# A change to a kernel

A Trainium2 kernel in raw Bass. Each change is traced through the code before it is run; then its result is given, and at the end why.

## The inputs

From the reference program:

~~~python
D_MODEL = 2048
BATCH = 1
SEQ = 256
DEPTH = 1
DEC_BATCH = 8
DEC_SEQ = 1
PAST_LEN = 2048
PAGE_SIZE = 128
CONV_WIDTH = D_MODEL // 2
RET_WIDTH = D_MODEL - CONV_WIDTH
RET_HEADS = 8
RET_HEAD_DIM = RET_WIDTH // RET_HEADS
CONV_K = 3
RET_CHUNK = 128
ROPE_BASE = 10000.0
IN_WIDTH = 3 * CONV_WIDTH + 4 * RET_WIDTH
PEER_HEADS = 8
PEER_NKEYS = 128
PEER_N = PEER_NKEYS * PEER_NKEYS
PEER_QDIM = 256
PEER_HALF = PEER_QDIM // 2
PEER_TOPK = 16
PEER_TOKEN_BLOCK = 128
EPS = 1e-6
GN_EPS = 1e-5
kernel_name = "hymba_conv_retention_peer_step"
_drawn_inputs = setup_inputs
def setup_inputs(seed: int = 0) -> dict:
    key = jax.random.key(seed)
    ks = jax.random.split(key, 16)
    f32 = jnp.float32
    nrm = lambda k, s, sc: jax.random.normal(k, s, f32) * sc
    return {
        'x_prompt': nrm(ks[0], (BATCH, SEQ, D_MODEL), 1.0),
        'x_sample': nrm(ks[1], (DEC_BATCH, DEC_SEQ, D_MODEL), 1.0),
        'state_conv': nrm(ks[2], (DEPTH, DEC_BATCH, CONV_K - 1, CONV_WIDTH), 1.0),
        'state_ret': nrm(ks[3], (DEPTH, DEC_BATCH, RET_HEADS, RET_HEAD_DIM, RET_HEAD_DIM), 1.0),
        'norm_mix_g': 1.0 + nrm(ks[4], (DEPTH, D_MODEL), 0.02),
        'w_in': nrm(ks[5], (DEPTH, D_MODEL, IN_WIDTH), D_MODEL ** -0.5),
        'conv_w': nrm(ks[6], (DEPTH, CONV_K, CONV_WIDTH), CONV_K ** -0.5),
        'ret_gn_g': 1.0 + nrm(ks[7], (DEPTH, RET_WIDTH), 0.02),
        'ret_gn_b': nrm(ks[8], (DEPTH, RET_WIDTH), 0.02),
        'w_out': nrm(ks[9], (DEPTH, D_MODEL, D_MODEL), D_MODEL ** -0.5),
        'norm_ffn_g': 1.0 + nrm(ks[10], (DEPTH, D_MODEL), 0.02),
        'peer_w_q': nrm(ks[11], (DEPTH, D_MODEL, PEER_HEADS * PEER_QDIM), D_MODEL ** -0.5),
        'peer_sub_keys': nrm(ks[12], (DEPTH, PEER_HEADS, 2, PEER_NKEYS, PEER_HALF), PEER_HALF ** -0.5),
        'peer_u': nrm(ks[13], (DEPTH, PEER_N, D_MODEL), D_MODEL ** -0.5),
        'peer_v': nrm(ks[14], (DEPTH, PEER_N, D_MODEL), PEER_HEADS ** -0.5),
        'norm_final_g': 1.0 + nrm(ks[15], (D_MODEL,), 0.02),
    }
def setup_inputs(seed=0):
    import zlib
    import numpy as np
    out = dict(_drawn_inputs(seed))
    spreads = {}
    factors = {'ret_gn_g': 11.877, 'ret_gn_b': 12.096, 'norm_final_g': 20.664, 'norm_ffn_g': 12.939}
    for name, (base, spread) in spreads.items():
        noise = np.random.default_rng([zlib.crc32(name.encode()), seed]).standard_normal(out[name].shape)
        drawn = base * np.exp(spread * noise) if base else spread * noise
        out[name] = __import__('jax').numpy.asarray(drawn.astype(out[name].dtype))
    for name, factor in factors.items():
        out[name] = (out[name] * factor).astype(out[name].dtype)
    return out
~~~

## The kernel

This version passes the check below. Parts that the changes do not touch are left out, as marked.

~~~python
from contextlib import ExitStack, contextmanager
import numpy as np
import concourse.bass as bass
from concourse import mybir
F32 = mybir.dt.float32
F32R = mybir.dt.float32r
U32 = mybir.dt.uint32
BF16 = mybir.dt.bfloat16
ALU = mybir.AluOpType
ACT = mybir.ActivationFunctionType
AX = mybir.AxisListType
P = 128
D = 2048
NPROMPT, NSAMPLE = 256, 8
T = NPROMPT + NSAMPLE
# ... lines 16 to 19 left out
NK, TOPK = 128, 16
# ... lines 21 to 23 left out
HALF = 8
# ... lines 25 to 30 left out
GROUPS = NK // GROUP
SPAN = 64
GB = 8
BATCHES = T // GB
STAGED = 3
# ... lines 36 to 38 left out
PARTS = 3
LEAD = 7
# ... lines 41 to 61 left out
ROUTE_AT = 32
ROUTE = ((LEAD + 1) * GROUP - ROUTE_AT) * T
# ... lines 64 to 85 left out
TOK = ((0, 128), (128, 128), (256, 8))
# ... lines 87 to 133 left out
    def did(self, ins):
        ins.then_inc(self.sem, 1)
        self.k += 1
# ... lines 137 to 146 left out
def build(nc, halves, xT, conv_state, ret_state, norm_mix, conv_w, gn_g, gn_b, norm_ffn, keysT, norm_fin,
          consts, out_yT, out_conv, out_pret, out_sret):
    with ExitStack() as ctx:
# ... lines 150 to 155 left out
        wlo = sb("wlo", [P, RING, HALF, P], F32R)
        xhi = sb("xhi", [P, CH, T], F32R)
        xlo = sb("xlo", [P, CH, T], F32R)
        acc = sb("acc", [P, CH, T])
        keep = sb("keep", [P, KEEP])
        gains = sb("gains", [P, 3, CH])
        stats = sb("stats", [P, 3, T])
        meansq, rstd, newton = stats[:, 0], stats[:, 1], stats[:, 2]
        total = newton
        i1T = sb("i1T", [P, T, 2], BF16)
        i2T = sb("i2T", [P, T, 2], BF16)
        gate_parts = stats[:].rearrange("p a t -> p (a t)").bitcast(BF16)\
            .rearrange("p (n t d) -> p n t d", n=PARTS, d=2)
        iota16 = sb("iota16", [P, NK], BF16)
        pair = sb("pair", [P, 2, T])
        warm = sb("warm", [P, 4])
        r_tok = sb("r_tok", [P, 3])
        mix = ExitStack()
        xghi = sb("xghi", [P, CH, T], F32R, mix)
        xglo = sb("xglo", [P, CH, T], F32R, mix)
        tables = sb("tables", [P, NCONST - KEEP], F32, mix)
        vT = sb("vT", [P, T], F32, mix)
        kT = sb("kT", [P, T], F32, mix)
        qT = sb("qT", [P, T], F32, mix)
        swapped = sb("swapped", [P, 2, T], F32, mix)
        rot = sb("rot", [P, T], F32, mix)
        v_tok = sb("v_tok", [P, 2, P], F32, mix)
        k_tok = sb("k_tok", [P, 2, P], F32, mix)
        vs_all = sb("vs_all", [P, P, NSAMPLE], F32, mix)
        outer = sb("outer", [P, NSAMPLE, P], F32, mix)
        scored = sb("scored", [P, 2, P], F32, mix)
        qx = sb("qx", [P, P], F32, mix)
        state1 = sb("state1", [P, P], F32, mix)
        state2 = sb("state2", [P, P], F32, mix)
        s_old = sb("s_old", [P, NSAMPLE, P], F32, mix)
        s_new = sb("s_new", [P, NSAMPLE, P], F32, mix)
        s_parts = sb("s_parts", [P, PARTS, NSAMPLE, P], BF16, mix)
        s_rest = sb("s_rest", [P, NSAMPLE, P], F32, mix)
        q_parts = sb("q_parts", [P, NSAMPLE, PARTS], BF16, mix)
        q_rest = sb("q_rest", [P, NSAMPLE], F32, mix)
        oT = sb("oT", [P, T], F32, mix)
        dev = sb("dev", [P, T], F32, mix)
        gnorm = sb("gnorm", [P, T], F32, mix)
        silu = sb("silu", [P, T], F32, mix)
        gate_raw = sb("gate_raw", [P, T], F32, mix)
        gn = sb("gn", [P, 2, HEADS], F32, mix)
        cw = sb("cw", [P, HEADS, 3], F32, mix)
        hcs = sb("hcs", [P, T], F32, mix)
        up = sb("up", [P, 2 + NPROMPT], F32, mix)
        us = sb("us", [P, 3, NSAMPLE], F32, mix)
        sconv = sb("sconv", [P, HEADS, 2, NSAMPLE], F32, mix)
        conv_out = sb("conv_out", [P, HEADS, 2 + 2 * NSAMPLE], F32, mix)
        yv = sb("yv", [P, T], F32, mix)
        rx = sb("rx", [P, T], F32, mix)
        rx2 = sb("rx2", [P, T], F32, mix)
        squares = sb("squares", [P, SQ_RING, T], F32, mix)
        mix.close()
        hid = sb("hid", [P, (LEAD + 1) * GROUP, T])
        here = hid[:, LEAD_TILES:].rearrange("p a t -> p (a t)").rearrange("p (i b k t) -> p i b k t", i=2, b=BLOCKS, k=QUAD)
        scope = ExitStack()
        route_mem = sb("route_mem", [P, ROUTE], F32, scope)
        scope.close()
        wexp_hi = sb("wexp_hi", [P, GROUP, T], F32R)
        wexp_lo = sb("wexp_lo", [P, GROUP, T], F32R)
        onehot1 = sb("onehot1", [P, GB, SPAN], BF16)
        gated1 = sb("gated1", [P, 2, PARTS, GB, SPAN], BF16)
        onehot2 = sb("onehot2", [P, 2, GB, P], BF16)
        assert SPAN * STAGED * GB <= GROUP * T
        stages = [sb("stage", [P, SPAN, STAGED * GB])[:],
                  route_mem[:, 0:SPAN * STAGED * GB].rearrange("p (k t) -> p k t", k=SPAN)]
        values = nc.dram_tensor("values", (P, NSAMPLE), F32).ap()
        gates = nc.dram_tensor("gates", (2 * QUADS, P, BLOCKS, QUAD, STAGED * GB), F32).ap()
        def carver(region):
            at = [0]
            def carve(*shape):
                n = int(np.prod(shape))
                at[0] += n
                assert at[0] <= ROUTE
                names = " ".join("abcd"[:len(shape)])
                return region[:, at[0] - n:at[0]].rearrange(f"p ({names}) -> p {names}",
# ... lines 236 to 243 stand in the diff
        idx4 = carve(2, 4, TOPK).bitcast(U32)
        sval = carve(2, HEADS, 2, TOPK)
        sidx = carve(2, HEADS, 2, TOPK)
        cand1 = carve(2, NCAND)
        cand2 = carve(2, NCAND)
        pval = carve(2, TOPK)
        ppos = carve(2, TOPK).bitcast(U32)
        idle = carve(1)
        rows_sb = carve(2, TOPK)
        samp = carve(HEADS, 2, NK)
        packed = carve(2, NK)
        packed2 = carve(2, NK)
        pshift = carve(3, HEADS, TOPK)
        pexp = carve(3, HEADS, TOPK)
        carve = carver(route_mem[:])
        cand = carve(2, HEADS, NCAND)
        places = carve(2, HEADS, TOPK)
        rows16 = carve(TOPK).bitcast(BF16).rearrange("p (n a) -> p n a", n=2)
        marks = carve(SETS * TOPK * TOPK // 2).bitcast(BF16)
        marked = carve(SETS * TOPK * TOPK // 2).bitcast(BF16)
        twin = carve(SETS * TOPK).bitcast(BF16).rearrange("p (m d) -> p m d", d=2)
        row_of = carve(SETS, TOPK)
        keys1 = carve(SETS * TOPK // 2).bitcast(BF16)
        keys2 = carve(SETS * TOPK // 2).bitcast(BF16)
        pkval = carve(2, TOPK)
        pkidx = carve(2, TOPK).bitcast(U32)
        pkids = carve(2, 1, TOPK)
        pkcand = carve(NCAND)
        pkcand2 = carve(NCAND)
        pkpicks = carve(3, TOPK)
        pkbest = pkpicks[:, 0]
        pkpos = carve(TOPK).bitcast(U32)
        pkplaces = carve(1, TOPK)
        picks = carve(3, 3, HEADS, TOPK)
        pickv, pick1, pick2 = (picks[:, n] for n in range(3))
        pgate = carve(3, HEADS, TOPK)
        ptotal = carve(3, HEADS)
        precip = carve(3, HEADS)
        gate_rest = carve(1, T)
        bank = [ctx.enter_context(nc.psum_tensor(f"bank{b}", [P, 512], F32)) for b in range(8)]
        ones, ident, iota = (keep[:, CONSTS[n][0]:sum(CONSTS[n])] for n in ("ones", "ident", "iota"))
        def table(name):
            a, n = CONSTS[name]
            return tables[:, a - KEEP:a - KEEP + n]
        raw_full = [sem(f"raw_full{s}") for s in range(RING)]
        hi_done = sem("hi_done")
        lo_done = sem("lo_done")
        half_used = sem("half_used")
        bank_free = [sem(f"bank_free{b}") for b in range(BANKS)]
        keep_in = sem("keep_in")
        consts_in = sem("consts_in")
        gain_in = sem("gain_in")
        warm_set = sem("warm_set")
        xh_ready = sem("xh_ready")
        x2_ready = sem("x2_ready")
        x2h_ready = sem("x2h_ready")
        r_turned = sem("r_turned")
        r_tok_ready = sem("r_tok_ready")
        silu_done = sem("silu_done")
        x_in = [sem(f"x_in{c}") for c in range(4)]
        keys_in = sem("keys_in")
        sq_ready = sem("sq_ready")
        sq_used = sem("sq_used")
        sq_summed = sem("sq_summed")
        sum_done = sem("sum_done")
        ms_ready = sem("ms_ready")
        root_ready = sem("root_ready")
        norm_ready = sem("norm_ready")
        swap_ready = sem("swap_ready")
        rot_ready = sem("rot_ready")
        values_saved = sem("values_saved")
        values_in = sem("values_in")
        outer_ready = sem("outer_ready")
        state2_ready = sem("state2_ready")
        turned = sem("turned")
        tok_ready = sem("tok_ready")
        att_ready = sem("att_ready")
        st_done = sem("st_done")
        s1_ready = sem("s1_ready")
        snew_ready = sem("snew_ready")
# ... lines 324 to 341 left out
        q_ready = sem("q_ready")
# ... lines 343 to 398 left out
        def _(sp):
# ... lines 400 to 435 left out
            for b, (c, n) in enumerate(FINAL):
# ... lines 437 to 499 left out
        def _(act):
            def hi_half(r, off):
# ... lines 502 to 505 left out
                nc.scalar.copy(whi[:, s], raw[:, s]).then_inc(hi_done, 1)
# ... lines 507 to 524 left out
            def state_part(p, n):
                sem_, of, done = ((snew_ready, s_new, s_part1), (s_rest1, s_rest, s_part2))[n]
                for t in range(2):
                    act.wait_ge(sem_, 2 * p + t + 1)
                    some = slice(4 * t, 4 * t + 4)
                    nc.scalar.copy(s_parts[:, n, some], of[:, some]).then_inc(done, 1)
            def high_y(p):
                act.wait_ge(y_made, p + 1)
                nc.scalar.copy(xhi[:, bass.ds(p, 1), :], yv[:].unsqueeze(1)).then_inc(y_high, 1)
            def swap(k):
                nc.scalar.copy(swapped[0:64, k - 1], bank[k][64:128, 0:T])
                nc.scalar.copy(swapped[64:128, k - 1], bank[k][0:64, 0:T]).then_inc(swap_ready, 1)
# ... lines 537 to 565 left out
            def head(h):
# ... lines 567 to 572 left out
                if att:
                    act.wait_ge(turned, h)
                    nc.scalar.copy(v_tok[:], bank[4][:, 0:2 * P].rearrange("p (c e) -> p c e", c=2))
                    nc.scalar.activation(k_tok[:], bank[5][:, 0:2 * P].rearrange("p (c e) -> p c e", c=2),
                                         ACT.Identity, scale=of_head("zeta", h - 1)).then_inc(tok_ready, 1)
                if norm:
                    root(h)
                if loads_tiles(h) and not first:
                    hi_half(r, 4)
                if att:
                    state_part(h - 1, 0)
                if loads_tiles(h) and not first:
                    hi_half(r, 5)
                if att:
                    act.wait_ge(st_done, h)
                    nc.scalar.copy(state1[:], bank[7][:, 0:P]).then_inc(s1_ready, 1)
                    state_part(h - 1, 1)
                if tiles:
                    tile_done(r, 1)
                    if not first:
                        act.wait_ge(rot_ready, h * 2)
                    swap(1)
                if loads_tiles(h) and not first:
                    ahead(r, 2)
                if att:
                    act.wait_ge(o_done, h)
                    nc.scalar.copy(oT[:, 0:NPROMPT], bank[6][:, 0:NPROMPT]).then_inc(o_ready, 1)
                if tiles:
                    tile_done(r, 2)
                    swap(2)
                if loads_tiles(h) and not first:
                    ahead(r, 3)
                if norm and (not isinstance(h, int) or h <= HEADS):
                    high_y(h - 2)
                if att:
                    act.wait_ge(dev_ready, h)
                    nc.scalar.activation(gnorm[:], dev[:], ACT.Square).then_inc(dsq_ready, 1)
                    act.wait_ge(bank_free[3], h)
                    if not (isinstance(h, int) and h < 2):
                        act.wait_ge(y_made, h - 1)
                    nc.scalar.activation(silu[:], gate_raw[:], ACT.Silu).then_inc(silu_done, 1)
            for h in range(2):
                head(h)
            with act.Fori(2, HEADS) as h:
                head(h)
            head(HEADS)
            r0 = W_CONV // 2
            ahead(r0, BANKS)
            head(HEADS + 1)
            ahead(r0, BANKS + 1)
            high_y(HEADS - 1)
            load_root(1)
            for k in range(BANKS + 2, T_CONV):
                ahead(r0, k)
            r0 = W_OUT // 2
            for c in range(CH):
                ahead(r0, c)
                act.wait_ge(x1_ready, c + 1)
                squares_of(c, CH + c, acc[:, c, :])
                times_gains(1, c)
            samp_sets = samp.rearrange("p h c k -> p (h c) k")
            def scores_out(j, b):
                act.wait_ge(sc_done, j + 1)
                if not isinstance(j, int) or j >= 2:
                    act.wait_ge(top_done, j - 1)
                if isinstance(j, int) and j == 0:
                    act.wait_ge(r_tok_ready, 1)
                for t in range(2):
                    nc.scalar.activation(sc[:, b, t], bank[4 + b][:, t * NK:(t + 1) * NK], ACT.Identity,
                                         scale=r_tok[:, t:t + 1])
                nc.scalar.activation(samp_sets[0:NSAMPLE, bass.ds(j, 1)],
                                     bank[4 + b][0:NSAMPLE, 2 * NK:3 * NK].unsqueeze(1), ACT.Identity,
                                     scale=r_tok[0:NSAMPLE, 2:3]).then_inc(sc_ready, 1)
            r0 = W_Q // 2
            act.wait_ge(keys_in, 32)
            def query_tiles(i):
                for k in range(4):
                    ahead(r0 + i * 2, k)
                    first = isinstance(i, int) and i == 0
                    if first and k == 0:
                        root_of_sum(2)
# ... lines 654 to 660 stand in the diff
                    nc.scalar.copy(xhi[:, bass.ds(i * 4 + k, 1), :], pair[:, k % 2].unsqueeze(1)).then_inc(x2h_ready, 1)
            query_tiles(0)
            with act.Fori(1, SETS // 4) as i:
                query_tiles(i)
            scores_out(SETS - 1, (SETS - 1) % 2)
            def gelu_out(r, k, g):
                tile_done(r, k)
                b = k % BANKS
                nc.scalar.activation(hid[:, slot_of(g, k)], bank[b][:, 0:T].unsqueeze(1), ACT.Gelu)\
                    .then_inc(bank_free[b], 1)
            def stage_out(n):
                act.wait_ge(gb_used, n + 1)
                b, t0 = n // STAGED, n % STAGED * GB
                i = stage_of(b)
                if t0 == 0 and stored_of(b, i):
                    act.wait_ge(gates_stored[i], 16 * stored_of(b, i))
                nc.scalar.copy(stages[i][:, :, t0:t0 + GB], bank[4 + n % 2][:].rearrange("p (t a) -> p a t", t=GB))\
                    .then_inc(gb_out, 1)
            def fetch_gates(g, i):
                wait_gates(act, g // (GROUPS // 2))
                act.dma_start(here[:, i], gates[2 * g + i]).then_inc(gates_in[i], 16)
            for n in range(LEAD_TILES):
                r, k = C_LEAD // 2, n
                ahead(r, k)
                if n == EXP_AT:
                    act.wait_ge(gate_shift, 1)
                    nc.scalar.activation(pexp[:, 0:2], pshift[:, 0:2], ACT.Exp)
                    nc.scalar.activation(pexp[0:NSAMPLE, 2], pshift[0:NSAMPLE, 2], ACT.Exp).then_inc(gate_exp, 1)
                for m in LEAD_BATCHES.get(n - 1, ()):
                    stage_out(m)
                if n == ROUTE_AT:
                    act.wait_ge(picks_turned, 1)
                gelu_out(C_LEAD // 2 + n // GROUP * (GROUP // 2), n % GROUP, n // GROUP)
            for m in LEAD_BATCHES[LEAD_TILES - 1]:
                stage_out(m)
            def weigh_hi(g, j, freed, buf):
                for k in (2 * j, 2 * j + 1):
                    if k == 0:
                        act.wait_ge(half_used, freed)
                    act.wait_ge(gt_ready, g * GROUP + k + 1)
                    nc.scalar.copy(expanded(buf)[0][:, k:k + 1], hid[:, slot_of(g, k)]).then_inc(wh_ready, 1)
                if j % 2 and g + 1 < GROUPS:
                    fetch_gates(g + 1, j // 2)
            def rounds(g):
                r = C_MAIN // 2 + g * (TILES_ROUND // 2)
                for k in range(TILES_ROUND):
                    ahead(r, k)
                    for m in ROUND_BATCHES.get((g, k - 1), ()):
                        stage_out(m)
                    if k < QUAD:
                        weigh_hi(g, k, RING * r, None)
                    elif g == MIXED - 1 and GROUP <= k < GROUP + QUAD:
                        weigh_hi(g + 1, k - GROUP, RING * r + 2 * GROUP, 0)
                    if 0 < k <= GROUP:
                        act.wait_ge(w_ready, g * GROUP + k)
                        gelu_out(r, k - 1, g + LEAD)
            def v_round(g, buf):
                r = C_TAIL // 2 + (g - MIXED) * (GROUP // 2)
                for k in range(GROUP):
                    ahead(r, k)
                    if k < QUAD:
                        weigh_hi(g + 1, k, RING * r, 1 - buf)
            for g in range(MIXED):
                rounds(g)
            for g in range(MIXED, GROUPS - 1):
                v_round(g, (g - MIXED) % 2)
            load_root(2)
            r = C_TAIL // 2 + (GROUPS - 1 - MIXED) * (GROUP // 2)
            for c in range(CH):
                if c % 2 == 0 and c // 2 < GROUP - 1:
                    ahead(r, c // 2)
                act.wait_ge(bank_free[c % BANKS],
                            FREED_TAIL + (GROUPS - 1 - MIXED) * (CH // BANKS) + c // BANKS + 1)
                squares_of(c, 2 * CH + c, acc[:, c, :])
                nc.scalar.activation(acc[:, c, :], acc[:, c, :], ACT.Identity, scale=gains[:, 2, c:c + 1])\
                    .then_inc(y_scaled, 1)
            root_of_sum(3)
        @block.tensor
        def _(pe):
            def half(r, off, out, mh, ml, start, stop, waits=()):
                s = off % RING
                pe.wait_ge(lo_done, RING * r + off + 1)
                for c in range(HALF):
# ... lines 744 to 747 left out
                    mm = nc.tensor.matmul(out, wlo[:, s, c], mh[c], start=False, stop=stop and c == HALF - 1)
                mm.then_inc(half_used, 1)
# ... lines 750 to 762 left out
            def sum_over_partitions(n):
# ... lines 764 to 767 left out
                for i, part in enumerate(parts):
                    if n == 3 and i:
                        pe.wait_ge(sq_ready, 3 * CH)
                    mm = nc.tensor.matmul(bank[7][:, 0:T], ones, part, start=i == 0, stop=i == len(parts) - 1)
                mm.then_inc(sum_done, 1)
            def norm_waits(base):
                return tuple({c: [(norm_ready, base + (s * HALF + c) // 2 + 1)] for c in range(0, HALF, 2)}
                             for s in range(2))
            def turn(p):
                pe.wait_ge(bank_free[0], p + 1)
                pe.wait_ge(rot_ready, 2 * p + 2)
                for t in range(2):
                    nc.tensor.transpose(bank[4][:, t * P:(t + 1) * P], vT[:, t * P:(t + 1) * P], ident)
                for t in range(2):
                    nc.tensor.transpose(bank[5][:, t * P:(t + 1) * P], kT[:, t * P:(t + 1) * P], ident)
                for t in range(2):
                    mm = nc.tensor.matmul(bank[6][:, t * P:(t + 1) * P], kT[:, t * P:(t + 1) * P],
                                          qT[:, t * P:(t + 1) * P], start=True, stop=True)
                mm.then_inc(turned, 1)
            def states(p):
                if not (isinstance(p, int) and p == 0):
                    pe.wait_ge(ms_ready, p)
                pe.wait_ge(tok_ready, p + 1)
                pe.wait_ge(att_ready, p + 1)
                for t in range(2):
                    mm = nc.tensor.matmul(bank[7][:, t * P:(t + 1) * P], k_tok[:, t], v_tok[:, t],
                                          start=True, stop=True)
                mm.then_inc(st_done, 1)
            def outputs(p):
                pe.wait_ge(s1_ready, p + 1)
                nc.tensor.matmul(bank[6][:, 0:P], v_tok[:, 0], scored[:, 0], start=True, stop=True)
                nc.tensor.matmul(bank[6][:, P:2 * P], v_tok[:, 1], scored[:, 1], start=True, stop=False)
                nc.tensor.matmul(bank[6][:, P:2 * P], state1[:], qx[:], start=False, stop=True)
                pe.wait_ge(q_parts_ready, p + 1)
                pe.wait_ge(s_parts_ready, 2 * p + 2)
                for b in range(NSAMPLE):
                    at = NPROMPT + PARTS * b
                    for n in range(PARTS):
                        mm = nc.tensor.matmul(bank[6][:, at:at + PARTS], s_parts[:, n, b], q_parts[:, b],
                                              start=n == 0, stop=n == PARTS - 1)
                mm.then_inc(o_done, 1)
            def mean(p):
                pe.wait_ge(o_ready, p + 1)
                pe.wait_ge(os_ready, p + 1)
                nc.tensor.matmul(bank[7][:, 0:T], ones, oT[:], start=True, stop=True).then_inc(mean_done, 1)
            def variance(p):
                pe.wait_ge(dsq_ready, p + 1)
                nc.tensor.matmul(bank[7][:, 0:T], ones, gnorm[:], start=True, stop=True).then_inc(var_done, 1)
            def head(h):
                r, first = h * 2, isinstance(h, int) and h == 0
                tiles, att, _ = steps_of(h)
                for k, part in enumerate((turn, states, outputs, mean)):
                    if att:
                        part(h - 1)
                    if tiles:
                        tile(r, k, h, k, xghi, xglo, norm_waits(0) if first and k == 0 else ({}, {}),
                             (lambda: sum_over_partitions(1)) if first and k == 2 else None)
                    elif loads_tiles(h):
                        tile(W_CONV // 2, k, W_CONV // BANKS, k, xghi, xglo)
                if att:
                    variance(h - 1)
            for h in range(2):
                head(h)
            with pe.Fori(2, HEADS) as h:
                head(h)
            head(HEADS)
            for k in range(BANKS, T_CONV):
                tile(W_CONV // 2, k, W_CONV // BANKS, k, xghi, xglo)
            def out_tiles(i):
                first = isinstance(i, int) and i == 0
                for k in range(4):
                    w = ({}, {})
                    if first and k == 0:
                        w = tuple({c: [(y_ready, y_turn(s * HALF + c) + 1)] for c in range(HALF)} for s in range(2))
                    if not first:
                        pe.wait_ge(x1_ready, i * 4 + k - 3)
                    tile(W_OUT // 2 + i * 2, k, FREED_U0 if first else None, k, xhi, xlo, w)
            out_tiles(0)
            with pe.Fori(1, CH // 4) as i:
                out_tiles(i)
            def score(j, b):
# ... lines 849 to 856 stand in the diff
                first = isinstance(i, int) and i == 0
                for k in range(4):
                    w = norm_waits(CH // 2) if first and k == 0 else ({}, {})
                    if first:
                        pe.wait_ge(x1_ready, CH - BANKS + k + 1)
                    else:
                        pe.wait_ge(q_ready, i * 4 + k - 3)
                    b = bank[k][:, 0:T]
                    r = W_Q // 2 + i * 2
                    half(r, 2 * k, b, [xghi[:, c, :] for c in range(HALF)], [xglo[:, c, :] for c in range(HALF)],
                         True, False, w[0])
                    if first and k == 0:
                        sum_over_partitions(2)
                    else:
                        if first and k == 1:
                            pe.wait_ge(x2_ready, 1)
                            for t, (t0, n) in enumerate(TOK):
                                mm = nc.tensor.matmul(bank[7][0:n, t:t + 1], rstd[:, t0:t0 + n], ident[:, 0:1],
                                                      start=True, stop=True)
                            mm.then_inc(r_turned, 1)
                            pe.wait_ge(keys_in, 32)
                        score(i * 4 + k - 1, (k - 1) % 2)
                    half(r, 2 * k + 1, b, [xghi[:, HALF + c, :] for c in range(HALF)],
                         [xglo[:, HALF + c, :] for c in range(HALF)], False, True, w[1])
            query_tiles(0)
            with pe.Fori(1, SETS // 4) as i:
                query_tiles(i)
            score(SETS - 1, (SETS - 1) % 2)
            def batch(n, e):
                pe.wait_ge(gb_ready, n + 1)
                if not (isinstance(n, int) and n < 2):
                    pe.wait_ge(gb_out, n - 1)
                for t in range(GB):
                    o = bank[4 + e][:, t * SPAN:(t + 1) * SPAN]
                    for part in range(PARTS):
                        mm = nc.tensor.matmul(o, onehot2[:, e, t], gated1[:, e, part, t],
                                              start=part == 0, stop=part == PARTS - 1)
                mm.then_inc(gb_used, 1)
            for k in range(GROUP):
                if k < BANKS:
                    pe.wait_ge(q_ready, SETS - BANKS + k + 1)
                    b = bank[k][:, 0:T]
                    for s in range(2):
                        w = {c: [(norm_ready, CH + s * HALF + c + 1)] for c in range(HALF)} if k == 0 else {}
                        half(C_LEAD // 2, 2 * k + s, b, [xhi[:, s * HALF + c, :] for c in range(HALF)],
                             [xlo[:, s * HALF + c, :] for c in range(HALF)], s == 0, s == 1, w)
                else:
                    tile(C_LEAD // 2, k, FREED_U0, k, xhi, xlo)
            def lead_tile(g, k):
                tile(C_LEAD // 2 + g * (GROUP // 2), k, FREED_U0 + g * (GROUP // BANKS), k, xhi, xlo)
            with pe.Fori(1, TURN_AT // GROUP) as g:
                for k in range(GROUP):
                    lead_tile(g, k)
            for n in range(TURN_AT // GROUP * GROUP, TURN_AT):
                lead_tile(n // GROUP, n % GROUP)
            pe.wait_ge(picks_ready, 1)
            for b, src in ((4, pick1), (5, pick2), (6, pgate)):
                for t, (t0, n) in enumerate(TOK):
                    flat = src[:, t].rearrange("p h k -> p (h k)")
                    mm = nc.tensor.transpose(bank[b][:, t0:t0 + n], flat[0:n], ident[0:n, 0:n])
            mm.then_inc(picks_turned, 1)
            for n in range(TURN_AT, LEAD_TILES):
                lead_tile(n // GROUP, n % GROUP)
                for m in LEAD_BATCHES.get(n, ()):
                    batch(m, m % 2)
            def v_tiles(r, k0, o4, off0, g, buf, hook):
                w_hi, w_lo = expanded(buf)
                for k in range(GROUP):
                    for s in range(2):
                        off = off0 + 2 * k + s
                        out_free(o4, off)
                        w = {0: [(w_ready, (g + 1) * GROUP)]} if k == 0 and s == 0 else {}
                        half(r, 2 * (k0 + k) + s, bank[off % BANKS][:, 0:T], [w_hi[:, c] for c in range(GROUP)],
                             [w_lo[:, c] for c in range(GROUP)], True, True, w)
                    hook(k0 + k)
            def rounds(g):
                r = C_MAIN // 2 + g * (TILES_ROUND // 2)
                o4 = FREED_MAIN + g * (OUTS_ROUND // BANKS)
                def hook(k):
                    for m in ROUND_BATCHES.get((g, k), ()):
# ... lines 937 to 950 left out
        def _(dve):
# ... lines 952 to 1203 left out
                if c:
                    conv_ahead(3 * j + 3)
            head(HEADS)
            ch.did(v.memset(up[:, 0:2], 0.0))
            channel(0)
            mean_square(1.0 / HD, GN_EPS, bank[7][:, 0:T], [(var_done, HEADS)])
            conv_ahead(BANKS + 1)
            normed(HEADS - 1)
            low_y(HEADS - 1)
            for c in range(1, HEADS):
                channel(c)
            for c in range(CH):
                ahead(W_OUT // 2, c)
                tile_done(W_OUT // 2, c)
                v.tensor_tensor(acc[:, c, :], bank[c % BANKS][:, 0:T], acc[:, c, :], ALU.add).then_inc(x1_ready, 1)
                if c:
                    add_square(c - 1, CH + c - 1, pair[:, (c - 1) % 2])
                    times_gains_low(1, c - 1)
            add_square(CH - 1, 2 * CH - 1, pair[:, 1])
            times_gains_low(1, CH - 1)
            def x2_product(n, e):
                if not (isinstance(n, int) and n < 2):
                    dve.wait_ge(norm_ready, CH + n - 1)
                c = bass.ds(n, 1)
                v.scalar_tensor_tensor(out=pair[:, e:e + 1], in0=acc[:, c, :],
                                       scalar=gains[:, 1, c], in1=rstd.unsqueeze(1),
                                       op0=ALU.mult, op1=ALU.mult).then_inc(x2_ready, 1)
            def x2_low(n, e):
                dve.wait_ge(x2h_ready, n + 1)
                c = bass.ds(n, 1)
                v.tensor_tensor(xlo[:, c, :], pair[:, e:e + 1], xhi[:, c, :].bitcast(F32), ALU.subtract)\
                    .then_inc(norm_ready, 1)
            def hold():
                ch.wait()
                v.memset(idle, 0.0)
            paced = [2 * C_LEAD + 2]
            def pace():
                n = paced[0]
                if n < 2 * (C_LEAD + BATCH_AT - 1) + 2:
                    lo_half(n // RING, n % RING)
                    paced[0] = n + 1
            def no_step():
                pass
            def top16(vals, idx, src, tmp, step=no_step):
                every = range(len(src))
                for t in every:
                    last = v.max(vals[t][:, 0:8], src[t])
                ch.did(last)
                hold()
                for t in every:
                    v.max_index(idx[t][:, 0:8], vals[t][:, 0:8], src[t])
                    last = v.match_replace(tmp[t], vals[t][:, 0:8], src[t], -3.0e38)
                ch.did(last)
                step()
                hold()
                for t in every:
                    last = v.max(vals[t][:, 8:16], tmp[t])
                ch.did(last)
                hold()
                for t in every:
                    last = v.max_index(idx[t][:, 8:16], vals[t][:, 8:16], tmp[t])
                return last
            def top_set(j, b, k, step=no_step):
                dve.wait_ge(sc_ready, j + 1)
                if not (isinstance(j, int) and j == 0):
                    dve.wait_ge(top_done, j)
                ch.wait()
                v.memset(idle, 0.0)
                top16([best4[:, t, k] for t in range(2)], [idx4[:, t, k] for t in range(2)],
                      [sc[:, b, t] for t in range(2)], [sc2[:, t] for t in range(2)], step).then_inc(top_done, 1)
            def keep_sets(i):
                dve.wait_ge(top_done, i * 4 + 4)
                heads = bass.ds(i * 2, 2)
                for t in range(2):
                    b4 = best4[:, t].rearrange("p (h c) k -> p h c k", c=2)
                    i4 = idx4[:, t].rearrange("p (h c) k -> p h c k", c=2)
                    v.tensor_copy(sval[:, t, heads], b4)
                    last = v.tensor_copy(sidx[:, t, heads], i4)
                ch.did(last)
            def query_tiles(i):
                for k in range(4):
                    ahead(W_Q // 2 + i * 2, k)
                    if isinstance(i, int) and k == 0:
                        reciprocal_root(HEADS + 2, rstd, bank[7][:, 0:T], 1.0 / D)
                        x2_product(0, 0)
                        continue
                    x2_product(i * 4 + k, k % 2)
                    x2_low(i * 4 + k - 1, (k - 1) % 2)
                    if isinstance(i, int) and k == 1:
                        dve.wait_ge(r_turned, 1)
                        v.tensor_copy(r_tok[:, 0:2], bank[7][:, 0:2])
                        v.tensor_copy(r_tok[0:NSAMPLE, 2:3], bank[7][0:NSAMPLE, 2:3]).then_inc(r_tok_ready, 1)
                    top_set(i * 4 + k - 1, (k - 1) % 2, (k - 1) % 4)
                    if k == 0:
                        keep_sets(i - 1)
            query_tiles(0)
            with ch.fori(1, SETS // 4, 4 * 3 + 1) as i:
                query_tiles(i)
            x2_low(CH - 1, 1)
            pace()
            top_set(SETS - 1, 1, 3, pace)
            keep_sets(SETS // 4 - 1)
            ch.wait()
            pace()
            def sums(out, lists, middle):
                first, second = lists
                at = 0
                for a0, na, nb in RECTS:
                    shape = middle + [na, nb]
                    k = len(middle)
                    place = (slice(None),) * k
                    o = out[place + (slice(at, at + na * nb),)]
                    o = o.rearrange("p (a b) -> p a b", a=na) if k == 1 else o.rearrange("p h (a b) -> p h a b", a=na)
                    last = v.tensor_tensor(o, first[place + (slice(a0, a0 + na),)].unsqueeze(k + 1).to_broadcast(shape),
                                           second[place + (slice(0, nb),)].unsqueeze(k).to_broadcast(shape), ALU.add)
                    at += na * nb
                return last
            def compare(n, m, with_, op):
                shape = [n, m * TOPK, TOPK // 2, 2]
                return v.tensor_tensor(marks[0:n, 0:m * TOPK * TOPK].rearrange("p (q a d) -> p q a d", a=TOPK // 2, d=2),
                                       twin[0:n, 0:m * TOPK].unsqueeze(2).to_broadcast(shape),
                                       with_[0:n].rearrange("p (a d) -> p a d", d=2).unsqueeze(1).to_broadcast(shape),
                                       op)
            def marked_sum(out, n, m, values, step):
                def view(x):
                    return x[0:n, 0:m * TOPK * TOPK].rearrange("p (m k a) -> p m k a", k=TOPK, a=TOPK)
                ch.did(v.tensor_tensor(view(marked), view(marks), values.to_broadcast([n, m, TOPK, TOPK]), ALU.mult))
                step()
                ch.wait()
                ch.did(v.tensor_reduce(out, view(marked), AX.X, ALU.add))
                ch.wait()
            def decode(n, m, places, ids1, ids2, out1, out2, step=no_step):
                def lists(x):
                    return x[0:n, 0:m * TOPK].rearrange("p (m a) -> p m a", a=TOPK)
                def pairs(x):
                    return x.rearrange("p m k -> p (m k)").unsqueeze(2).to_broadcast([n, m * TOPK, 2])
                v.tensor_copy(lists(keys1)[:, :, 0:1], ids1[:, :, 0:1])
                v.tensor_tensor(lists(keys1)[:, :, 1:], ids1[:, :, 1:], ids1[:, :, :TOPK - 1], ALU.subtract)
                v.tensor_copy(lists(keys2), ids2)
                ch.did(v.tensor_copy(twin[0:n, 0:m * TOPK], pairs(places)))
                ch.wait()
                ch.did(compare(n, m, rows16[:, 0], ALU.is_ge))
                ch.wait()
                marked_sum(out1, n, m, lists(keys1).unsqueeze(2), step)
                marked_sum(row_of[0:n, 0:m], n, m, rows16[0:n, 1].unsqueeze(1).unsqueeze(1), step)
                step()
                ch.did(v.tensor_tensor(twin[0:n, 0:m * TOPK], pairs(places), pairs(row_of[0:n, 0:m]), ALU.subtract))
                ch.wait()
                ch.did(compare(n, m, iota16[:, 0:TOPK], ALU.is_equal))
                ch.wait()
                marked_sum(out2, n, m, lists(keys2).unsqueeze(2), step)
            dve.wait_ge(keys_in, 32)
            v.tensor_copy(iota16[:], iota)
            ch.did(v.tensor_copy(rows16, rows_sb))
            for t in range(2):
                last = sums(cand[:, t], (sval[:, t, :, 0], sval[:, t, :, 1]), [P, HEADS])
            ch.did(last)
            def route(h):
                sel = slice(h, h + 1)
                ch.wait()
                ch.did(v.tensor_copy(cand1.unsqueeze(2), cand[:, :, sel]))
                hold()
                ch.did(top16([pval[:, t] for t in range(2)], [ppos[:, t] for t in range(2)],
                             [cand1[:, t] for t in range(2)], [cand2[:, t] for t in range(2)], pace))
                ch.wait()
                v.tensor_copy(pickv[:, 0:2, sel], pval.unsqueeze(2))
# ... lines 1370 to 1472 left out
            def weigh(g, j, buf):
                if j < QUAD:
                    for k in (2 * j, 2 * j + 1):
# ... lines 1476 to 1480 left out
                        one = hid[:, slot_of(g, k)].rearrange("p a t -> p (a t)").rearrange("p (b t) -> p b t", b=BLOCKS)
                        v.tensor_tensor(one, one, here[:, k // QUAD, :, k % QUAD], ALU.mult).then_inc(gt_ready, 1)
                if 0 < j <= QUAD:
                    hi, lo = expanded(buf)
                    for k in (2 * j - 2, 2 * j - 1):
                        dve.wait_ge(wh_ready, g * GROUP + k + 1)
                        v.tensor_tensor(lo[:, k:k + 1], hid[:, slot_of(g, k)], hi[:, k:k + 1].bitcast(F32),
# ... lines 1488 to 1541 left out
def kernel(x_prompt, x_sample, state_conv, state_ret, norm_mix_g, w_in, conv_w, ret_gn_g, ret_gn_b, w_out,
# ... lines 1543 to 1553 left out
    u = a(peer_u)[0].reshape(NK, P, CH, P).transpose(0, 3, 2, 1)
# ... lines 1555 to 1573 left out
    arrays = {
# ... lines 1575 to 1583 left out
        "keysT": np.ascontiguousarray(a(peer_sub_keys)[0].reshape(SETS, NK, P).transpose(2, 0, 1)),
# ... lines 1585 to 1600 left out
~~~

## The check

Each version is built for the chip and then run in the instruction-level simulator with its race detector on. The run must end, and the outputs must be finite and agree with the reference within bounds. A version can fail by a data race, a semaphore race, a deadlock, NaN or inf, wrong values, a read of memory that it has not written, or a refusal by the build. The simulator fills memory that was never written with NaN and refuses most reads of bytes that still belong to an earlier tile.

## Change 1, to the kernel above

~~~diff
--- before.py
+++ after.py
@@ -236,8 +236,10 @@
                                                             **dict(zip("abcd", shape)))
             return carve
         carve = carver(hid[:, ROUTE_AT:].rearrange("p a t -> p (a t)"))
+        qs0 = carve(T)
         keys_sb = carve(SETS, NK)
-        qs = carve(2, T)
+        qs1 = carve(3 * P)
+        qs = (hid[:, ROUTE_AT:].rearrange("p a t -> p (a t)")[:, 0:3 * P], qs1)
         sc = carve(2, 2, NK)
         sc2 = carve(2, NK)
         best4 = carve(2, 4, TOPK)
@@ -654,7 +656,7 @@
                     tile_done(r0 + i * 2, k)
                     if not (first and k < 2):
                         act.wait_ge(sc_done, i * 4 + k - 1)
-                    nc.scalar.copy(qs[:, k % 2], bank[k][:, 0:T]).then_inc(q_ready, 1)
+                    nc.scalar.copy(qs[k % 2][:, 0:T], bank[k][:, 0:T]).then_inc(q_ready, 1)
                     if not (first and k == 0):
                         scores_out(i * 4 + k - 1, (k - 1) % 2)
                     act.wait_ge(x2_ready, i * 4 + k + 1)
@@ -849,8 +851,8 @@
                 pe.wait_ge(q_ready, j + 1)
                 if not isinstance(j, int) or j >= 2:
                     pe.wait_ge(sc_ready, j - 1)
-                for t, (t0, n) in enumerate(TOK):
-                    mm = nc.tensor.matmul(bank[4 + b][0:n, t * NK:(t + 1) * NK], qs[:, b, t0:t0 + n],
+                for t in range(3):
+                    mm = nc.tensor.matmul(bank[4 + b][:, t * NK:(t + 1) * NK], qs[b][:, t * P:(t + 1) * P],
                                           keys_sb[:, j, :], start=True, stop=True)
                 mm.then_inc(sc_done, 1)
             def query_tiles(i):
~~~

### Trace

1. The hunks, in order.
- Hunk 1: the `carve` layout over `hid[:, ROUTE_AT:]` changes. `qs0 = carve(T)` now comes first, then `keys_sb`, then `qs1 = carve(3 * P)`. `qs` becomes a tuple: `qs[0]` is region columns 0:384, `qs[1]` is `qs1`.
- Hunk 2: the ScalarE copy out of `bank[k]` writes `qs[k % 2][:, 0:T]`; `q_ready` is unchanged.
- Hunk 3: in `score`, the three matmuls write all 128 partitions of `bank[4 + b]`, with stationary operand `qs[b][:, t * P:(t + 1) * P]`; `sc_done` is unchanged.

2. Layout, in fp32 columns of the region. T = 256 + 8 = 264. `keysT` reshapes 8 × 2 × 128 × 128 values to `(SETS, NK, P)`, so SETS = 16 and `keys_sb` takes 2048 columns.
- Before: `keys_sb` 0:2048, `qs` 2048:2576.
- After: `qs0` 0:264, `keys_sb` 264:2312, `qs1` 2312:2696, `sc` from 2696.
- Growth is 120 columns, 480 bytes, inside the existing `hid`. `assert at[0] <= ROUTE` needs GROUP, whose line is left out, so the total cannot be formed.

3. Are the shapes legal? The stationary operand is [128, 128] fp32 in SBUF, the moving operand `keys_sb[:, j, :]` is [128, 128], and the output is 128 partitions × 128 columns at 0, 128 and 256. The last ends at column 384 of 512, inside one bank. Each matmul has `start=True, stop=True`, so nothing accumulates. The subscripts `k % 2` and `b` are Python integers even inside `Fori`, since `k` comes from `range(4)`, so the tuple index resolves at build time.

4. Set j = 0, b = 0 (i = 0, k = 1). ScalarE wrote `qs[0][:, 0:264]` at k = 0, ordered by `pe.wait_ge(q_ready, j + 1)` = 1. The matmul at t = 2 reads columns 256:384. Who writes 264:384? Those are `keys_sb[:, 0, 0:120]`. The line `pe.wait_ge(keys_in, 32)` stands just before this first `score` call, so the keys have landed. The DMA lines are left out; the wait is what the printed code gives. The printed code shows no later write to `keys_sb` during the query phase, so the even sets 0, 2, …, 14 read defined bytes.

5. Does the copy into `qs[0]` touch the keys? It stops at column 264, where `keys_sb` begins. Reuse is guarded by `act.wait_ge(sc_done, i * 4 + k - 1)`: at n = 2 it waits for 1, the score of set 0; at n = 15 it waits for 14, the score of set 13, which last read `qs[1]`. That closes the overwrite.

6. Set j = 1, b = 1 (i = 0, k = 2). ScalarE wrote `qs1[:, 0:264]`, region 2312:2576, at k = 1. The matmuls at t = 0 and 1 read 2312:2568, all written. The one at t = 2 reads `qs1[:, 256:384]`, region 2568:2696. Who writes 2576:2696? The only writer of `qs1` is the copy with `[:, 0:T]`. `sc` starts at 2696, past the pad. `gelu_out` writes `hid` only after the query loop, and holds slots from ROUTE_AT on until `act.wait_ge(picks_turned, 1)`. So 120 columns on all 128 partitions are read under the name `hid` with no write under that name before.

7. What do those bytes hold? `hid` is declared directly after `mix.close()`, so it can take the space that `xghi`, `xglo` and the following mix tiles held. The pad lies (32 × 264 + 2576) × 4 = 44,096 to 44,576 bytes into `hid`. `xghi` and `xglo` take 16 × 264 × 4 = 16,896 bytes each, 33,792 together, so the pad falls past them, among `tables` and the mixer's working tiles; NCONST is left out, so the exact tile cannot be named. Either the bytes still belong to such an earlier tile, or they were never written. Both are the same class of read, and the simulator refuses the first kind at the instruction. The old code read only `t0:t0 + n` = 256:264 and never reached them.

8. Would the values matter if the read went through? Stationary column m feeds output partition m, so the pad fills partitions 8 to 127 of columns 256:384. `scores_out` reads that block only as `bank[4 + b][0:NSAMPLE, 2 * NK:3 * NK]`. The outputs would stay right; the fault is the read itself.

9. Bank hazards from the wider write. `pe.wait_ge(sc_ready, j - 1)` holds set j until ScalarE has finished set j − 2 in the same bank, and `scores_out` waits on `sc_done` ≥ j + 1. These guards cover the whole bank, so the added quadrants raise no collision.

10. Weighing. The build limits hold as far as the printed lines show, and no wait was removed. The read of `qs1[:, 264:384]` happens on every schedule, first at set 1, t = 2, and again at each odd set. With `hid` laid over the closed `mix` tiles, the expected first failure is a refused read of bytes not written under `hid`.

Verdict before the run: it reads memory that it has not written, or goes out of bounds (chance of passing: 12 in 100).

### Result

The version read memory that it had not written, or went out of bounds.

~~~text
RuntimeError: Attempt to read data for sbuf tensor hid (id: 59) accessed memory that's potentially conflicting with
  - tables (line 151, 
~~~

## Trying a fix

Steps 6 and 7 found it: the refused `hid` (id 59) read is likely `qs1[:, 256:384]`, whose columns 264:384 have no writer. The message names `tables`, the earlier tile; the list is cut there. The repair tried here writes that pad before set 1; `qs[0]`'s pad holds landed keys.

~~~diff
--- before.py
+++ after.py
@@ -657,4 +657,6 @@
                     if not (first and k < 2):
                         act.wait_ge(sc_done, i * 4 + k - 1)
+                    if first and k == 1:
+                        nc.scalar.copy(qs1[:, T:3 * P], bank[k][:, 0:3 * P - T])
                     nc.scalar.copy(qs[k % 2][:, 0:T], bank[k][:, 0:T]).then_inc(q_ready, 1)
                     if not (first and k == 0):
~~~

The 120 finite columns are written on all 128 partitions, ahead of the copy whose `q_ready` increment set 1 awaits, and later copies stop at T. No count and no space total changes. The source, `bank[1]` columns 0:120, is complete after `tile_done`. The remaining risk is an unordered last reader of `tables` in left-out code, or a fault in the moved layout that the refusal hid; both look small. Chance of passing: 88 in 100.

The patched version passed the check.

The run confirms that writing `qs1[:, T:3 * P]` ends the refusal and that no later fault shows; the patched version was not run on a chip. The message identifies the earlier tile by name, not by its number: line 151 of the kernel is among the left-out lines 150 to 155, and `tables` is declared further down. The patch only quiets the check, since the outputs use none of the pad's results. It keeps the whole change and adds one ScalarE copy. `score` is another place to mend: at odd sets its t = 2 read could stop at column 264. That `tile_done` covers the new read rests on left-out lines, though the old copy relies on it too.

## Why change 1 failed

The deciding rule is the checker's, stated in "The check": most reads of bytes that still belong to an earlier tile are refused, whether or not the result is used. Before the change, `qs[:, b, t0:t0 + n]` kept every read within the 264 columns that ScalarE writes. Only the checker objects: the Trainium skill, "TensorE: Matmul & The Clock Gate", gives the product as `lhsT.T @ rhs`, so the pad reaches only output partitions 8 to 127 of the t = 2 block, which `scores_out` leaves out.

The trace in hindsight. Step 6 decided it, and it holds; step 8 also holds, and is why values copied from `bank[1]` do as well as any others.

The result settles step 7's open choice: the bytes still belonged to an earlier tile, and the first one named is among those that step 7 expected. Step 7 rested on an assumed start of `hid` at `xghi` and on CH = 16; that value does follow from the printed `reshape(NK, P, CH, P)` of `peer_u`.

Step 4 rested on the left-out keys DMA; the patched version keeps that read and passes. Step 2's open `assert at[0] <= ROUTE` held, since the kernel built. Step 6's remark on slots leaned on the unprinted `slot_of`.

To carry over. When a read is widened, even where the extra results are discarded, compare the read range with the written range for each buffer of the pair. In a tensor laid over closed tiles, every byte that is read needs, for most reads, a write under the new name before that read; otherwise the read must stop short of it.
